# A change to a kernel

A Trainium2 kernel in Tile. Each change is traced through the code before it is run; then its result is given, and at the end why.

## The inputs

From the reference program:

~~~python
D_MODEL = 1024
BATCH = 1
SEQ = 256
DEPTH = 2
HEAD_DIM = 64
ROPE_THETA = 10000.0
SWA_HEADS = 16
SWA_KV_HEADS = 4
SWA_WINDOW = 128
SWA_BLOCK = 128
SWA_Q = SWA_HEADS * HEAD_DIM
SWA_KV = SWA_KV_HEADS * HEAD_DIM
SWA_IN = SWA_Q + 2 * SWA_KV
NSA_HEADS = 16
NSA_KV_HEADS = 4
CMP_LEN = 32
CMP_STRIDE = 16
CMP_HIDDEN = 256
SEL_BLOCK = 64
SEL_TOPN = 16
NSA_WINDOW = 512
NSA_QCHUNK = 32
SEL_FORCE = 1e4
NSA_Q = NSA_HEADS * HEAD_DIM
NSA_KV = NSA_KV_HEADS * HEAD_DIM
NSA_IN = NSA_Q + 6 * NSA_KV + 3 * NSA_HEADS
D_FF = 3584
N_EXPERTS = 8
TOP_K = 2
DN_ALPHA = (2 * DEPTH) ** 0.25
DN_BETA = (8 * DEPTH) ** -0.25
LN_EPS = 1e-5
NEG_INF = -1e30
N_EVEN = (DEPTH + 1) // 2
N_ODD = DEPTH // 2
kernel_name = 'hybrid_swa_sink_nsa_moe_deepnorm'
~~~

The reference program's inputs, by name, type and shape:

~~~text
x: float32 [1, 256, 1024]
a_w_in: float32 [1, 1024, 1536]
a_w_out: float32 [1, 1024, 1024]
a_sinks: float32 [1, 16]
b_w_in: float32 [1, 1024, 2608]
b_w_out: float32 [1, 1024, 1024]
b_cmp_pos_k: float32 [1, 32, 64]
b_cmp_pos_v: float32 [1, 32, 64]
b_cmp_k_w1: float32 [1, 2048, 256]
b_cmp_k_w2: float32 [1, 256, 64]
b_cmp_v_w1: float32 [1, 2048, 256]
b_cmp_v_w2: float32 [1, 256, 64]
ffn_w_gate: float32 [1, 1024, 3584]
ffn_w_up: float32 [1, 1024, 3584]
ffn_w_down: float32 [1, 3584, 1024]
moe_router: float32 [1, 1024, 8]
moe_w_gate: float32 [1, 8, 1024, 3584]
moe_w_up: float32 [1, 8, 1024, 3584]
moe_w_down: float32 [1, 8, 3584, 1024]
ln_gain: float32 [2, 2, 1024]
ln_bias: float32 [2, 2, 1024]
~~~

## The kernel

This version passes the check below. Parts that the changes do not touch are left out, as marked.

~~~python
from contextlib import ExitStack
import numpy as np
import concourse.bass as bass
import concourse.tile as tile
from concourse import mybir
from concourse._compat import with_exitstack
F32 = mybir.dt.float32
# ... lines 8 to 13 stand in the diff
P = 128
S = 256
NT = S // P
D = 1024
KT = D // P
HD = 64
NH = 16
NKV = 4
G = NH // NKV
DFF = 3584
FC = 512
NFC = DFF // FC
NE = 8
CMP_LEN = 32
CMP_STRIDE = 16
NCMP = (S - CMP_LEN) // CMP_STRIDE + 1
CP = 16
CMP_HID = 256
SWA_IN = 1536
NSA_IN = 2608
SCALE = HD ** -0.5
ALPHA = 4 ** 0.25
# ... lines 36 to 44 stand in the diff
    import ml_dtypes
    f32, bf16 = np.float32, ml_dtypes.bfloat16
    inv = f32(1.0) / (f32(10000.0) ** (np.arange(0, HD, 2, dtype=f32) / f32(HD)))
    ang = np.arange(S, dtype=f32)[:, None] * inv[None, :].astype(f32)
    cos, sin = np.cos(ang).astype(f32), np.sin(ang).astype(f32)
    rope = np.stack([np.concatenate([cos, cos], 1), np.concatenate([-sin, sin], 1)], 1)
    rope = np.concatenate([rope, rope * f32(SCALE)], 1)
    i, j = np.arange(P)[:, None], np.arange(P)[None, :]
    tri = np.where(j <= i, 0.0, NEG)
    upper = np.where(j > i, 0.0, NEG)
    masks = np.stack([np.concatenate([tri] * 4, 1),
                      np.concatenate([upper, tri] * 2, 1)], 1)
    eye = np.eye(P)
    before = (i < j) * 1.0
    bf = np.concatenate([eye, before, np.ones((P, P)), masks.reshape(P, -1)], 1)
# ... lines 60 to 66 stand in the diff
@with_exitstack
def trunk(ctx: ExitStack, tc: tile.TileContext, a, out, dbg=None):
    nc = tc.nc
    dbg = dbg or {}
    PE, ACT, DVE, POOL, SP = nc.tensor, nc.scalar, nc.vector, nc.gpsimd, nc.sync
    const = ctx.enter_context(tc.tile_pool(name="const", bufs=1))
    act = ctx.enter_context(tc.tile_pool(name="act", bufs=1))
    wts = ctx.enter_context(tc.tile_pool(name="wts", bufs=1))
    psum = ctx.enter_context(tc.tile_pool(name="psum", bufs=8, space=bass.MemoryType.PSUM))
    def bank(dtype=F32):
        return psum.tile([P, 512], dtype, name="ps", tag="ps")
    cbf = const.tile([P, 3 * P + 2 * 512], BF16, name="cbf")
# ... lines 79 to 88 stand in the diff
    def split(hi, lo, src):
        ACT.activation(hi, src, AF.Copy)
        DVE.tensor_tensor(lo, src, hi.bitcast(F32), op=OP.subtract)
    PART = 2048
    order, raws, ready = [], [], []
    state = {"loaded": 0, "ahead": RAW, "more": None, "there": 0, "grain": 1}
    def new_raw():
        pool, n = state["more"] or (None, 0)
        if state["there"] < n:
            state["there"] += 1
            return pool.tile([P, PART], F32, name="more", tag="more", bufs=n), 1
        return wts.tile([P, PART], F32, name="raw", tag="raw", bufs=RAW), 0
    def plan(src, exact=True, part=PART):
        kt, cols = src.shape[0] // P, src.shape[1]
        n = max(i for i in range(1, part // cols + 1) if kt % i == 0)
        for k0 in range(0, kt, n):
            order.append((src[k0 * P:(k0 + n) * P, :], n, cols, exact))
    def load():
        while state["loaded"] < len(order) and len(raws) < state["ahead"]:
            src, n, cols, exact = order[state["loaded"]]
            state["loaded"] += 1
            raw, there = new_raw()
            raw = raw[:, :n * cols].rearrange("p (k f) -> p k f", k=n)
            SP.dma_start(raw, src.rearrange("(k p) f -> p k f", p=P))
            raws.append((raw, exact, there))
    def feed():
        load()
        raw, exact, there = raws.pop(0)
        state["there"] -= there
        if exact:
            n, cols = raw.shape[1:]
            hi, lo = (wts.tile([P, PART], F32R, name=x, tag=x, bufs=LIVE)[:, :n * cols]
                      .rearrange("p (k f) -> p k f", k=n) for x in ("hi", "lo"))
            step = min(n, state["grain"])
            for k in range(0, n, step):
                split(hi[:, k:k + step, :], lo[:, k:k + step, :], raw[:, k:k + step, :])
            ready.append((hi, lo))
        else:
            ready.append((raw,))
        load()
    def take(count=1, spare=None):
        spare = max(0, LIVE - count) if spare is None else spare
        while (raws or state["loaded"] < len(order)) and len(ready) < count + spare:
            feed()
        parts = ready[:count]
        del ready[:count]
        return parts
    def mm3(ps, lhs, w, first, last):
        (xh, xl), (wh, wl) = lhs, w
        PE.matmul(ps, xh, wh, start=first, stop=False)
        PE.matmul(ps, xh, wl, start=False, stop=False)
        PE.matmul(ps, xl, wh, start=False, stop=last)
    def gemm(ps, T, part, k0, kt, cols=slice(None)):
        wh, wl = part
        for k in range(wh.shape[1]):
            mm3(ps, (T[0][:, k0 + k, :], T[1][:, k0 + k, :]), (wh[:, k, cols], wl[:, k, cols]),
                k0 + k == 0, k0 + k == kt - 1)
    def new_T():
        return tuple(act.tile([P, KT, P], F32R, name=n, tag=n, bufs=2) for n in ("Th", "Tl"))
    def transposed(src):
        T = new_T()
        for h in range(2):
            ps = bank().rearrange("p (k t) -> p k t", k=4)
            for k in range(4):
                PE.transpose(ps[:, k, :], src[:, (4 * h + k) * P:(4 * h + k + 1) * P], ident)
            split(T[0][:, 4 * h:4 * h + 4, :], T[1][:, 4 * h:4 * h + 4, :], ps)
        return T
    class Lazy(dict):
        def __init__(self, make):
            super().__init__()
            self.make = make
        def __missing__(self, t):
            self[t] = self.make(t)
            return self[t]
    def project(Ts, width, outs, whole=0):
        outs.update({t: bank()[:, :width] for t in range(NT)})
        k0 = 0
        if whole:
            Ts[0]
            parts = take(whole)
            for t in range(NT):
                for i, part in enumerate(parts):
                    gemm(outs[t], Ts[t], part, i * KT // whole, KT)
                    yield
        while not whole and k0 < KT:
            part, = take()
            for t in range(NT):
                gemm(outs[t], Ts[t], part, k0, KT)
                yield
            k0 += part[0].shape[1]
    def one(g):
        next(g, None)
        yield
    def after(n, g):
        for _ in range(n):
            yield
        yield from g
    def weave(main, *side):
        for _ in main:
            for g in side:
                next(g, None)
        return side
    def together(*gens):
        gens = list(gens)
        while gens:
            gens = [g for g in gens if next(g, gens) is not gens]
    def together_gen(*gens):
        gens = list(gens)
        while gens:
            gens = [g for g in gens if next(g, gens) is not gens]
            yield
    def run(*gens):
        for g in gens:
            yield from g
    class Norm:
# ... lines 204 to 210 stand in the diff
            self.gain, self.bias = gain, bias
            for dst, src in ((gain, a["ln_gain"]), (bias, a["ln_bias"])):
                ACT.dma_start(dst, src[i, j:j + 1, :].to_broadcast([P, D]))
        def load_raw(self):
            gb = wts.tile([P, PART], F32, name="raw", tag="raw", bufs=RAW)
            self.load(gb[:, :D], gb[:, D:])
# ... lines 217 to 234 stand in the diff
            if t == 1:
                Ts[0]
            self.apply(t)
    def out_half(oTs, norm, Ts):
        ps = [bank() for _ in range(NT)]
        parts = take(2, 1)
        for t in range(NT):
            for i, part in enumerate(parts):
                gemm(ps[t], oTs[t], part, i * KT // 2, KT)
            norm.add(t, 1, ps[t])
            norm.close(t, Ts)
    def keep(name, xs):
        if name in dbg:
            for t in range(NT):
                SP.dma_start(dbg[name][t * P:(t + 1) * P, :], xs[t])
    def rotate(pool, ps, t, n, scaled=0):
        A, B = (pool.tile([P, 8, HD], F32, name="rot", tag="pt", bufs=PT)[:, :n, :] for _ in range(2))
        H = HD // 2
        def tab(k, lo, hi):
            return rope[:, t, 2 * scaled + k, lo:hi].unsqueeze(1).to_broadcast([P, n, hi - lo])
        DVE.tensor_tensor(A, ps, tab(0, 0, HD), op=OP.mult)
        DVE.tensor_tensor(B[:, :, :H], ps[:, :, H:], tab(1, 0, H), op=OP.mult)
        DVE.tensor_tensor(B[:, :, H:], ps[:, :, :H], tab(1, H, HD), op=OP.mult)
        DVE.tensor_tensor(A, A, B, op=OP.add)
        return A
    def four_T(src):
        pb = bank().rearrange("p (k t) -> p k t", k=4)
        for g in range(4):
            PE.transpose(pb[:, g, :], src[:, g].rearrange("p a d -> p (a d)"), ident)
        return pb
    def queries(pool, dst, ps, t, gap=1):
        q = rotate(pool, ps.rearrange("p (h d) -> p h d", d=HD), t, 8, 1)
        qs = pool.tile([P, 8, 2, HD], F32R, name="qs", tag="p", bufs=PB)
        split(qs[:, :, 0, :], qs[:, :, 1, :], q)
        for _ in range(gap):
            yield
        for h in (0, 4):
            ACT.activation(dst[:, h:h + 4, :], four_T(qs[:, h:h + 4].bitcast(F32)), AF.Copy)
    def twice(k):
        return k.unsqueeze(2).to_broadcast([P, NKV, 2, HD])
    def keys(pool, hi, lo, ps, t):
        k = rotate(pool, ps, t, NKV)
        kd = pool.tile([P, 2, NKV, 2, HD], F32R, name="kd", tag="p", bufs=PB)
        split(kd[:, 0], kd[:, 1], twice(k))
        yield
# ... lines 280 to 291 left out
    def out_first(oTs, norm):
        ps, cur = [], []
        def add(j):
            if j == 0:
                ps.extend(bank() for _ in range(NT))
            if j % 4 == 0:
                cur[:] = take(1, 1 + j // 4)
            wh, wl = cur[0]
            for t in range(NT):
                mm3(ps[t], (oTs[t][0][:, j, :], oTs[t][1][:, j, :]), (wh[:, j % 4, :], wl[:, j % 4, :]),
                    j == 0, j == KT - 1)
                if j == KT - 1:
                    norm.add(t, 0, ps[t])
        return add
    def pairs(units, oTs, norm):
        add = out_first(oTs, norm)
# ... lines 308 to 322 left out
    def plan_swiglu(w):
        back = None
        for wg, wu, wd in w:
            for c in range(NFC):
# ... lines 327 to 331 left out
                back = wd[f, :]
# ... lines 333 to 351 left out
    Ts = Lazy(lambda t: transposed(xs[t]))
# ... lines 353 to 363 left out
    with tc.tile_pool(name="swa", bufs=1) as pool:
        PT, PB = 6, 6
# ... lines 366 to 373 left out
        def unit(t, j):
            g, nk = j // 2, (t + 1) * P
            hs = slice(2 * j, 2 * j + 2)
            mx = pool.tile([P, 6, 2], F32, name="mx", bufs=6)
            p = pool.tile([P, 2, S], F32, name="p", tag="p2", bufs=5)[:, :, :nk]
            ps = bank()[:, :2 * nk]
            s = ps.rearrange("p (h k) -> p h k", h=2)
            PE.matmul(ps, identb, (mask_band if t else mask_tri)[:, :2 * nk], start=True, stop=False,
                      skip_group_check=True)
            for i in range(2):
                for part in range(2):
                    PE.matmul(s[:, i, :], qT[t][:, 2 * j + i, :], kT[:, part, g, :nk], start=False,
                              stop=i == 1 and part == 1, skip_group_check=True)
            DVE.tensor_reduce(mx[:, 0, :], s, axis=AX.X, op=OP.max, negate=True)
            DVE.tensor_tensor(mx[:, 1, :], mx[:, 0, :], nsink[:, 1, hs], op=OP.min)
            for i in range(2):
                ACT.activation(p[:, i, :], s[:, i, :], AF.Exp, bias=mx[:, 1, i:i + 1], accum_out=mx[:, 4, i:i + 1])
            yield
            DVE.tensor_tensor(mx[:, 2, :], mx[:, 1, :], nsink[:, 0, hs], op=OP.add)
            ACT.activation(mx[:, 3, :], mx[:, 2, :], AF.Exp)
            DVE.tensor_tensor(mx[:, 5, :], mx[:, 3, :], mx[:, 4, :], op=OP.add)
            DVE.reciprocal(mx[:, 5, :], mx[:, 5, :])
            for i in range(2):
                DVE.tensor_scalar(p[:, i, :], p[:, i, :], mx[:, 5, i:i + 1], None, op0=OP.mult)
            yield
            pb = bank()[:, :2 * nk]
            for k in range(t + 1):
                for i in range(2):
                    n = 2 * k + i
                    PE.transpose(pb[:, n * P:(n + 1) * P], p[:, i, k * P:(k + 1) * P], ident)
            pt = pool.tile([P, 2 * S], F32, name="pt", tag="pt", bufs=PT)[:, :2 * nk]
            ACT.activation(pt, pb, AF.Copy)
            yield
            po = bank()
            for k in range(t + 1):
                for i in range(2):
                    n = 2 * k + i
                    PE.matmul(po[i * HD:(i + 1) * HD, :P], v[:, k, g, :], pt[:, n * P:(n + 1) * P],
                              start=k == 0, stop=k == t, skip_group_check=True)
            split(oTs[t][0][:, j, :], oTs[t][1][:, j, :], po[:, :P])
        ps_kv, ps_q = {}, [{}, {}]
        for _ in project(Ts, 512, ps_kv, 4):
            pass
        together(*weave(project(Ts, 512, ps_q[0]), run(*(keys_values(ps_kv[t], t) for t in range(NT)))))
        oTs = Lazy(lambda t: new_T())
        norm = Norm(xs, 0, 0).load_raw()
        att = pairs(lambda j: [unit(0, j), unit(1, j)], oTs, norm)
# ... lines 421 to 430 stand in the diff
            if whole:
                parts = take(2)
                for t in range(n):
                    for i, part in enumerate(parts):
                        gemm(ps[t], Ts[t], part, i * KT // 2, KT)
            else:
                for i in range(2):
                    part, = take()
                    for t in range(n):
                        gemm(ps[t], Ts[t], part, i * KT // 2, KT)
        def down(c, hTs, ys, last, between=None):
            def add(t, i, part):
                for k in range(2):
                    for o in range(2):
                        mm3(ys[t][o], (hTs[t][0][:, 2 * i + k, :], hTs[t][1][:, 2 * i + k, :]),
                            (part[0][:, k, o * 512:(o + 1) * 512], part[1][:, k, o * 512:(o + 1) * 512]),
                            c == 0 and i + k == 0, c == NFC - 1 and i + k == 2)
            if last is None:
                for i in range(2):
                    part, = take()
                    for t in range(n):
                        add(t, i, part)
                    if i == 0 and between:
                        between()
            else:
                if between:
                    between()
                parts = take(2)
                for t in range(n):
                    for i, part in enumerate(parts):
                        add(t, i, part)
                    last(t, ys[t])
        back = None
        for job, (Ts, follow, last) in enumerate(jobs):
            ys = None
            for c in range(NFC):
                gs = [bank() for _ in range(n)]
                gate_up(gs, Ts, c == 0)
                hs = []
                for t in range(n):
                    h = pool.tile([P, FC], F32, name="h", bufs=n + 1)
                    ACT.activation(h, gs[t], AF.Silu)
                    hs.append(h)
                us = [bank() for _ in range(n)]
                gate_up(us, Ts, False)
                for t in range(n):
                    DVE.tensor_tensor(hs[t], hs[t], us[t], op=OP.mult)
                hTs = []
                def turn():
                    for t in range(n):
                        ps = bank().rearrange("p (k t) -> p k t", k=4)
                        for k in range(4):
                            PE.transpose(ps[:, k, :], hs[t][:, k * P:(k + 1) * P], ident)
                        hT = [pool.tile([P, 4, P], F32R, name=x, tag=x, bufs=hbufs) for x in ("hTh", "hTl")]
                        split(hT[0], hT[1], ps)
                        hTs.append(hT)
                if back:
                    back(turn)
                else:
                    turn()
                if ys is None:
                    ys = [[bank() for _ in range(2)] for _ in range(n)]
                follow(c)
                back = (lambda between=None, c=c, hTs=hTs, ys=ys, last=last:
                        down(c, hTs, ys, last if c == NFC - 1 else None, between))
# ... lines 496 to 510 stand in the diff
        posT = pool.tile([P, 2, CMP_LEN // 2], F32, name="posT")
        posn = pool.tile([CMP_LEN // 2, 2, P], F32, name="posn")
        for k, pos in enumerate(("b_cmp_pos_k", "b_cmp_pos_v")):
            ACT.dma_start(posn[:, k, :], a[pos][0].rearrange("(k s) d -> k (s d)", s=2))
        wk2 = pool.tile([P, 2, 2, HD], F32, name="wk2")
        wv2 = pool.tile([P, 2, HD], F32, name="wv2")
        for e in range(2):
            ACT.dma_start(wk2[:, :, e, :], a["b_cmp_k_w2"][0].rearrange("(k p) d -> p k d", p=P))
        ACT.dma_start(wv2, a["b_cmp_v_w2"][0].rearrange("(k p) d -> p k d", p=P))
        gate = pool.tile([P, NT, NH, 3], F32, name="gate")
        kT = pool.tile([P, 2, NKV, 2, S], F32R, name="kT")
        v = pool.tile([P, NT, 2, NKV, HD], F32, name="v")
        qT = [pool.tile([P, NH, P], F32R, name=f"qT{t}") for t in range(NT)]
        kcc = pool.tile([P, NKV, 2, CP], F32R, name="kcc")
        vcc = pool.tile([P, 2, 4, 2, HD], F32, name="vcc")
        cT = [pool.tile([P, NKV, S], F32, name="cT", tag="p", bufs=PB) for _ in range(2)]
        def blocks_in(ps, t):
            ps = ps.rearrange("p (h d) -> p h d", d=HD)
            ds = []
            for k in range(2):
                src = rotate(pool, ps[:, :NKV, :], t, NKV) if k == 0 else ps[:, NKV:, :]
                d = pool.tile([P, NKV, 2, HD], F32, name="d", tag="pt", bufs=PT)
                ACT.activation(d, twice(src), AF.Copy)
                ds.append(d)
            yield
            for k in range(2):
                (ACT.copy if k else DVE.tensor_copy)(cT[k][:, :, t * P:(t + 1) * P], four_T(ds[k]))
        def compress():
            C = NKV * CP
            pb = bank()
            for k in range(2):
                PE.transpose(pb[:, k * 16:(k + 1) * 16], posn[:, k, :], ident[:16, :16])
            DVE.tensor_copy(posT, pb[:, :32].rearrange("p (a b) -> p a b", a=2))
            hc = bank().rearrange("p (k h) -> p k h", k=2)[:C]
            Xs = []
            for k in range(2):
                X = pool.tile([P, CMP_LEN // 2, NKV, CP], F32, name="X", tag="p", bufs=PB)
                POOL.memset(X[:, CMP_LEN // 4:, :, NCMP:], 0.0)
                for s in range(2):
                    rows = slice(s * HD, (s + 1) * HD)
                    for hf in range(2):
                        n, ls = CP - hf, slice(hf * 8, (hf + 1) * 8)
                        src = cT[k][rows].rearrange("p g (c l) -> p g l c", l=CMP_STRIDE)[:, :, s::2, hf:]
                        DVE.tensor_tensor(
                            X[rows, ls, :, :n].rearrange("p l g c -> p g l c"), src[:, :, :, :n],
# ... lines 556 to 651 left out
        def unit(t, j, heads):
# ... lines 653 to 669 left out
            for i in range(n):
                for br in range(2):
                    ACT.activation(p[:, i, br, :], s[:, i, br, :], AF.Exp, bias=mx[:, 0, i, br:br + 1],
                                   accum_out=mx[:, 1, i, br:br + 1])
            yield
            DVE.reciprocal(mx[:, 2], mx[:, 1])
            DVE.tensor_tensor(mx[:, 2], mx[:, 2], gate[:, t, hs, 1:3], op=OP.mult)
            for i in range(n):
                for br in range(2):
                    DVE.tensor_scalar(p[:, i, br, :], p[:, i, br, :], mx[:, 2, i, br:br + 1], None, op0=OP.mult)
            yield
            steps = [(i, br, k) for k in range(t + 1) for br in range(2) for i in range(n)]
            pb = bank()
            for m, (i, br, k) in enumerate(steps):
                PE.transpose(pb[:, m * P:(m + 1) * P], p[:, i, br, k * P:(k + 1) * P], ident)
            pt = pool.tile([P, 512], F32, name="pt", tag="pt", bufs=PT)
            ACT.activation(pt, pb, AF.Copy)
            yield
            if heads[0] == 0:
                sums[t, j] = bank()[:, :P]
            po = sums[t, j]
            for m, (i, br, k) in enumerate(steps):
                h = heads[i]
                PE.matmul(po[h * HD:(h + 1) * HD, :], v[:, k, br, g, :], pt[:, m * P:(m + 1) * P],
                          start=k + br == 0, stop=False, skip_group_check=True)
            if heads[-1] == 1:
                PE.matmul(po, vcc[:, j // 4, j % 4].rearrange("p e d -> p (e d)"), pcT[:, t, j // 4, :], start=False,
                          stop=True, skip_group_check=True)
                split(oTs[t][0][:, j, :], oTs[t][1][:, j, :], po)
        ps = [{} for _ in range(6)]
        for _ in project(Ts, 512, ps[0], 2):
            pass
        comp = compress()
        together(*weave(project(Ts, 512, ps[1]), run(*(blocks_in(ps[0][t], t) for t in range(NT)), one(comp))))
        together(*weave(project(Ts, 280, ps[2]), run(one(comp), *(selected(ps[1][t], t) for t in range(NT)))))
        next(comp)
        together(*weave(project(Ts, 280, ps[3]), run(*(window(ps[2][t], t) for t in range(NT)))))
        next(comp)
        together(*weave(project(Ts, 512, ps[4]), run(one(comp), *(window_gates(ps[3][t], t) for t in range(NT)), one(comp))))
        oTs = Lazy(lambda t: new_T())
        norm = Norm(xs, 1, 0).load_raw()
        att = pairs(lambda j: [unit(1, j, (0,)), unit(1, j, (1,)), unit(0, j, (0, 1))], oTs, norm)
        rest = weave(project(Ts, 512, ps[5]),
                     run(one(comp), *(queries(pool, qT[t][:, 0:8, :], ps[4][t], t) for t in range(NT))), after(3, att))
        together(compressed(0), *rest,
# ... lines 715 to 772 stand in the diff
    most = moe.tile([P, 1], F32, name="most")
# ... lines 774 to 855 stand in the diff
    for t in range(NT):
        for h in range(2):
            norm.stats(t, h)
        norm.apply(t)
        SP.dma_start(out[0, t * P:(t + 1) * P, :], acc[t])
_INS = ["x", "a_w_in", "a_w_out", "a_sinks", "b_w_in", "b_w_out", "b_cmp_pos_k", "b_cmp_pos_v",
        "b_cmp_k_w1", "b_cmp_k_w2", "b_cmp_v_w1", "b_cmp_v_w2", "ffn_w_gate", "ffn_w_up", "ffn_w_down",
        "moe_router", "moe_w_gate", "moe_w_up", "moe_w_down", "ln_gain", "ln_bias"]
def kernel(**inputs):
    import concourse.bacc as _bacc
    from concourse.bass_utils import run_bass_kernel_spmd as _run
    nc = _bacc.Bacc("TRN2", target_bir_lowering=False, num_devices=1)
    given = {n: np.ascontiguousarray(inputs[n]) for n in _INS}
    given.update(constants())
    arrays, aps = {}, {}
# ... lines 871 to 873 left out
    out = nc.dram_tensor("out_0", (1, S, D), F32, kind="ExternalOutput").ap()
# ... lines 875 to 878 left out
~~~

## The check

Each version is built for the chip and then run in the instruction-level simulator with its race detector on. The run must end, and the outputs must be finite and agree with the reference within bounds. A version can fail by a data race, a semaphore race, a deadlock, NaN or inf, wrong values, a read of memory that it has not written, or a refusal by the build. The simulator fills memory that was never written with NaN and refuses most reads of bytes that still belong to an earlier tile. Tile gives a tile its slot at its first write; tiles of one tag take their slots in the order in which the code first writes them, while other ready work may be reordered; a deadlock over slots is found when the kernel is built.

## Change 1, to the kernel above

~~~diff
--- before.py
+++ after.py
@@ -8,6 +8,7 @@
 F32R = mybir.dt.float32r
 BF16 = mybir.dt.bfloat16
 I32 = mybir.dt.int32
+U32 = mybir.dt.uint32
 AF = mybir.ActivationFunctionType
 OP = mybir.AluOpType
 AX = mybir.AxisListType
@@ -36,9 +37,9 @@
 EPS = 1e-5
 NEG = -1e30
 CAP = 128
-RAW = 5
+RAW = 6
 LIVE = 3
-MORE = 4
+MORE = 6
 LAG = 3
 GRAIN = 8
 def constants():
@@ -60,7 +61,7 @@
     c = np.arange(CP)[None, :]
     seen = ((CMP_STRIDE * c + CMP_LEN - 1 <= np.arange(S)[:, None]) & (c < NCMP)) * 1.0
     cmp_mask = np.stack([np.where(seen > 0, 0.0, NEG), seen], 1)
-    fl = np.concatenate([eye, np.broadcast_to(j, (P, P)), np.broadcast_to(np.arange(NE)[None, :], (P, NE)),
+    fl = np.concatenate([eye, np.broadcast_to(j + 1, (P, P)), np.broadcast_to(np.arange(NE)[None, :], (P, NE)),
                          np.full((P, 1), -0.5), (i // CP == np.arange(8)[None, :]) * 1.0], 1)
     return {"rope": rope.astype(f32), "cbf": bf.astype(bf16), "cf": fl.astype(f32),
             "cmask": cmp_mask.astype(f32)}
@@ -79,10 +80,10 @@
     cf = const.tile([P, 2 * P + NE + 9], F32, name="cf")
     rope = const.tile([P, NT, 4, HD], F32, name="rope")
     cmask = const.tile([P, NT, 2, CP], F32, name="cmask")
-    xs = [act.tile([P, D], F32, name="x", tag="x", bufs=4) for _ in range(NT)]
+    xs = [act.tile([P, D], F32, name=f"x{t}") for t in range(NT)]
     SP.dma_start(cf[:, :P], a["cf"][:, :P])
     SP.dma_start(xs[0], a["x"][0, :P, :])
-    ident, iota, iota8, mhalf, own = (
+    ident, iota1, iota8, mhalf, own = (
         cf[:, :P], cf[:, P:2 * P], cf[:, 2 * P:2 * P + NE], cf[:, 2 * P + NE:2 * P + NE + 1], cf[:, 2 * P + NE + 1:])
     identb, before, ones = cbf[:, :P], cbf[:, P:2 * P], cbf[:, 2 * P:3 * P]
     mask_tri, mask_band = (cbf[:, 3 * P + 512 * k:3 * P + 512 * (k + 1)] for k in range(2))
@@ -204,7 +205,6 @@
         def __init__(self, xs, i, j):
             self.xs = xs
             self.at = i, j
-            self.pre = [act.tile([P, D], F32, name="x", tag="x", bufs=4) for _ in range(NT)]
             self.st = [act.tile([P, 2, 6], F32, name="st", bufs=2) for _ in range(NT)]
         def load(self, gain, bias):
             i, j = self.at
@@ -217,18 +217,21 @@
             return self
         def add(self, t, h, ps):
             s = slice(h * 512, (h + 1) * 512)
-            DVE.scalar_tensor_tensor(self.pre[t][:, s], self.xs[t][:, s], ALPHA, ps, op0=OP.mult, op1=OP.add)
+            DVE.scalar_tensor_tensor(self.xs[t][:, s], self.xs[t][:, s], ALPHA, ps, op0=OP.mult, op1=OP.add)
             self.stats(t, h)
         def stats(self, t, h):
-            DVE.bn_stats(self.st[t][:, h, :], self.pre[t][:, h * 512:(h + 1) * 512])
-        def apply(self, t):
+            DVE.bn_stats(self.st[t][:, h, :], self.xs[t][:, h * 512:(h + 1) * 512])
+        def moments(self, t):
             mv = act.tile([P, 4], F32, name="mv", bufs=2)
             DVE.bn_aggr(mv[:, 0:2], self.st[t])
             DVE.tensor_scalar_add(mv[:, 2:3], mv[:, 1:2], EPS)
             POOL.tensor_tensor(mv[:, 3:4], mv[:, 2:3], mhalf, op=OP.pow)
+            return mv
+        def apply(self, t):
+            mv = self.moments(t)
             for h in range(2):
                 s = slice(h * 512, (h + 1) * 512)
-                v = self.pre[t][:, s]
+                v = self.xs[t][:, s]
                 DVE.scalar_tensor_tensor(v, v, mv[:, 0:1], self.gain[:, s], op0=OP.subtract, op1=OP.mult)
                 DVE.scalar_tensor_tensor(v, v, mv[:, 3:4], self.bias[:, s], op0=OP.mult, op1=OP.add)
         def close(self, t, Ts):
@@ -421,10 +424,8 @@
         rest = weave(project(Ts, 512, ps_q[1]),
                      run(*(queries(pool, qT[t][:, 0:8, :], ps_q[0][t], t) for t in range(NT))), after(2, att))
         together(*rest, *(after(t, queries(pool, qT[t][:, 8:16, :], ps_q[1][t], t, 3)) for t in range(NT)))
-    x1 = norm.pre
-    Ts = Lazy(lambda t: transposed(x1[t]))
+    Ts = Lazy(lambda t: transposed(xs[t]))
     out_half(oTs, norm, Ts)
-    xs = x1
     keep("x1", xs)
     def swiglu(pool, jobs, n, hbufs):
         def gate_up(ps, Ts, whole):
@@ -496,15 +497,21 @@
         back()
     with tc.tile_pool(name="ffn", bufs=1) as pool:
         norm = Norm(xs, 0, 1).load_raw()
-        x2 = norm.pre
-        Tb = Lazy(lambda t: transposed(x2[t]))
+        Tb = Lazy(lambda t: transposed(xs[t]))
         def add_ffn(t, ys):
             for o in range(2):
                 norm.add(t, o, ys[o])
             norm.close(t, Tb)
         swiglu(pool, [(Ts, lambda c: None, add_ffn)], NT, 2 * NT)
-    xs, Ts = norm.pre, Tb
+    Ts = Tb
     keep("x2", xs)
+    rt = const.tile([P, KT, NE], F32, name="rt")
+    gbT = const.tile([P, 2, KT], F32, name="gbT")
+    zeros = const.tile([P, P], BF16, name="zeros")
+    POOL.memset(zeros, 0.0)
+    ACT.dma_start(rt, a["moe_router"][0].rearrange("(k p) e -> p k e", p=P))
+    for k, v in enumerate(("ln_gain", "ln_bias")):
+        ACT.dma_start(gbT[:, k, :], a[v][1, 0, :].rearrange("(k p) -> p k", p=P))
     SP.dma_start(cmask, a["cmask"].rearrange("(t p) k c -> p t k c", p=P))
     with tc.tile_pool(name="nsa", bufs=1) as pool:
         PT, PB = 8, 4
@@ -715,58 +722,204 @@
                  *(after(t, queries(pool, qT[t][:, 8:16, :], ps[5][t], t, 3)) for t in range(NT)),
                  after(7, compressed(1)))
     moe = ctx.enter_context(tc.tile_pool(name="moe", bufs=1))
-    state.update(more=(moe, MORE), ahead=RAW + MORE, grain=GRAIN)
-    x3 = norm.pre
-    Ts = Lazy(lambda t: transposed(x3[t]))
-    out_half(oTs, norm, Ts)
-    xs = x3
+    state.update(more=(moe, MORE), ahead=RAW + MORE)
+    top, hot, w2t, slot = (moe.tile([P, NT] + n, F32, name=name) for name, n in (
+        ("top", [8]), ("hot", [2, NE]), ("w2t", [4]), ("slot", [NE])))
+    gates = moe.tile([P, NT, NE, 3], BF16, name="gates")
+    gate = moe.tile([P, NT, 2, NE], F32, name="gate")
+    idx = moe.tile([P, NT, 8], U32, name="idx")
+    asg = moe.tile([P, NT, NE], F32, name="asg")
+    asb = moe.tile([P, NT, NE], BF16, name="asb")
+    x3p = [moe.tile([P, 3, D], BF16, name=f"x3p{t}") for t in range(NT)]
+    zs, yTs, logits = {}, {}, {}
+    def centre(t, mv):
+        zs[t] = act.tile([P, D], F32, name="z", tag="Th", bufs=2)
+        for h in range(2):
+            s = slice(h * 512, (h + 1) * 512)
+            DVE.tensor_scalar(zs[t][:, s], xs[t][:, s], mv[:, 0:1], mv[:, 3:4], op0=OP.subtract, op1=OP.mult)
+    def turn(t):
+        yT = yTs[t] = act.tile([P, KT, P], F32, name="yT", tag="Tl", bufs=2)
+        for h in range(2):
+            ps = bank().rearrange("p (k t) -> p k t", k=4)
+            for k in range(4):
+                PE.transpose(ps[:, k, :], zs[t][:, (4 * h + k) * P:(4 * h + k + 1) * P], ident)
+            for k in range(4):
+                i = 4 * h + k
+                if t and h:
+                    DVE.tensor_scalar(yT[:, i, :], ps[:, k, :], gbT[:, 0, i:i + 1], gbT[:, 1, i:i + 1],
+                                      op0=OP.mult, op1=OP.add)
+                else:
+                    ACT.activation(yT[:, i, :], ps[:, k, :], AF.Identity, scale=gbT[:, 0, i:i + 1],
+                                   bias=gbT[:, 1, i:i + 1])
+    def router(t):
+        logits[t] = bank()[:, :NE]
+        for k in range(KT):
+            PE.matmul(logits[t], yTs[t][:, k, :], rt[:, k, :], start=k == 0, stop=k == KT - 1)
+    def top2(t):
+        DVE.max(top[:, t], logits[t])
+        DVE.max_index(idx[:, t], top[:, t], logits[t])
+        DVE.tensor_tensor(hot[:, t], iota8.unsqueeze(1).to_broadcast([P, 2, NE]),
+                          idx[:, t, :2].unsqueeze(2).to_broadcast([P, 2, NE]), op=OP.is_equal)
+        DVE.tensor_tensor(asb[:, t], hot[:, t, 0], hot[:, t, 1], op=OP.add)
+        DVE.tensor_tensor(asg[:, t], hot[:, t, 0], hot[:, t, 1], op=OP.add)
+    def place(t):
+        ps = bank()[:, :NE]
+        for k in range(t):
+            PE.matmul(ps, ones, asb[:, k, :], start=k == 0, stop=False)
+        PE.matmul(ps, before, asb[:, t, :], start=t == 0, stop=True)
+        DVE.scalar_tensor_tensor(slot[:, t], ps, 1.0, asg[:, t], op0=OP.add, op1=OP.mult)
+    def share(t):
+        d, e, f, r = (w2t[:, t, k:k + 1] for k in range(4))
+        DVE.tensor_tensor(d, top[:, t, 1:2], top[:, t, 0:1], op=OP.subtract)
+        ACT.activation(e, d, AF.Exp)
+        DVE.tensor_scalar_add(f, e, 1.0)
+        DVE.reciprocal(f, f)
+        DVE.tensor_tensor(r, e, f, op=OP.mult)
+        g, rest = gate[:, t, 0], gate[:, t, 1]
+        DVE.tensor_scalar(g, hot[:, t, 0], f, None, op0=OP.mult)
+        DVE.scalar_tensor_tensor(g, hot[:, t, 1], r, g, op0=OP.mult, op1=OP.add)
+        DVE.tensor_copy(gates[:, t, :, 0], g)
+        DVE.tensor_tensor(rest, g, gates[:, t, :, 0], op=OP.subtract)
+        DVE.tensor_copy(gates[:, t, :, 1], rest)
+        DVE.tensor_tensor(gates[:, t, :, 2], rest, gates[:, t, :, 1], op=OP.subtract)
+    def natural(t):
+        for h in range(2):
+            s = slice(h * 512, (h + 1) * 512)
+            for x, y, op in ((zs[t], norm.gain, OP.mult), (xs[t], norm.bias, OP.add)):
+                (POOL if t > h else DVE).tensor_tensor(xs[t][:, s], x[:, s], y[:, s], op=op)
+            ACT.activation(x3p[t][:, 0, s], xs[t][:, s], AF.Copy)
+    def rest(t, h, k):
+        s = slice(h * 512, (h + 1) * 512)
+        if k == 0:
+            DVE.tensor_tensor(zs[t][:, s], xs[t][:, s], x3p[t][:, 0, s], op=OP.subtract)
+            ACT.activation(x3p[t][:, 1, s], zs[t][:, s], AF.Copy)
+        else:
+            DVE.tensor_tensor(x3p[t][:, 2, s], zs[t][:, s], x3p[t][:, 1, s], op=OP.subtract)
+    class Expert:
+        def __init__(self, slot_e, gate_e):
+            self.slot, self.gate = slot_e, gate_e
+            self.banks = {}
+        def cover(self):
+            for h in range(2):
+                self.banks[h] = bank()
+                PE.matmul(self.banks[h], zeros, cbf[:, :512], start=True, stop=False, skip_group_check=True)
+        def gather(self):
+            pick = moe.tile([P, NT, CAP], BF16, name="pick", bufs=2)
+            self.T = new_T()
+            def choose(t):
+                DVE.tensor_scalar(pick[:, t, :], iota1, self.slot(t), None, op0=OP.is_equal)
+            def product(ps, h, k, part, t, **how):
+                f = slice((4 * h + k) * P, (4 * h + k + 1) * P)
+                PE.matmul(ps[:, k * P:(k + 1) * P], x3p[t][:, part, f], pick[:, t, :], **how)
+            choose(0)
+            if self.banks:
+                yield
+                for h in range(2):
+                    for part in range(3):
+                        for k in range(4):
+                            product(self.banks[h], h, k, part, 0, start=False, stop=False, skip_group_check=True)
+                    if h == 0:
+                        yield
+            choose(1)
+            if self.banks:
+                yield
+            for h in range(2):
+                if self.banks:
+                    ps = self.banks[h]
+                    for part in range(3):
+                        for k in range(4):
+                            product(ps, h, k, part, 1, start=False, stop=part == 2, skip_group_check=True)
+                else:
+                    ps = bank()
+                    for k in range(4):
+                        for part in range(3):
+                            for t in range(NT):
+                                product(ps, h, k, part, t, start=part + t == 0, stop=part + t == 3)
+                split(*(x[:, 4 * h:4 * h + 4, :] for x in self.T), ps.rearrange("p (k s) -> p k s", k=4))
+                yield
+            if self.banks:
+                yield
+                yield
+            ps = bank(BF16)
+            for t in range(NT):
+                PE.transpose(ps[:, t * P:(t + 1) * P], pick[:, t, :], identb)
+            self.back = moe.tile([P, NT, P], F32R, name="back", bufs=2)
+            ACT.activation(self.back, ps[:, :NT * P].rearrange("p (t q) -> p t q", t=NT), AF.Copy)
+            ps = bank()
+            for t in range(NT):
+                PE.matmul(ps[:, :3], pick[:, t, :], self.gate(t), start=t == 0, stop=t == NT - 1)
+            self.share = moe.tile([P, 1], F32, name="share", bufs=2)
+            DVE.tensor_reduce(self.share, ps[:, :3], axis=AX.X, op=OP.add)
+        def combine(self, _, ys):
+            yh, yl = (act.tile([P, D], F32R, name=x, tag=x, bufs=2) for x in ("Th", "Tl"))
+            for o, y in enumerate(ys):
+                s = slice(o * 512, (o + 1) * 512)
+                ACT.activation(yh[:, s], y, AF.Identity, scale=self.share)
+                DVE.scalar_tensor_tensor(yl[:, s], y, self.share, yh[:, s].bitcast(F32), op0=OP.mult, op1=OP.subtract)
+            for o in range(2):
+                s = slice(o * 512, (o + 1) * 512)
+                for t in range(NT):
+                    ps = bank()
+                    PE.matmul(ps, self.back[:, t, :], yh[:, s], start=True, stop=False)
+                    PE.matmul(ps, self.back[:, t, :], yl[:, s], start=False, stop=True)
+                    DVE.tensor_tensor(acc[t][:, s], acc[t][:, s], ps, op=OP.add)
+    experts = [Expert(lambda t, e=e: slot[:, t, e:e + 1], lambda t, e=e: gates[:, t, e, :])
+               for e in range(dbg.get("experts", NE))]
+    class Coming:
+        def __init__(self, e, steps):
+            self.e, self.steps = e, steps
+        def __getitem__(self, t):
+            next(self.steps, None)
+            return self.e.T
+        def finish(self):
+            for _ in self.steps:
+                pass
+    coming = [Coming(x, x.gather()) for x in experts]
+    ps = [bank() for _ in range(NT)]
+    parts = take(2, 1)
+    for i, part in enumerate(parts):
+        gemm(ps[0], oTs[0], part, i * KT // 2, KT)
+    with tc.manual_schedule(engines={PE.engine, DVE.engine, POOL.engine, ACT.engine}):
+        norm.add(0, 1, ps[0])
+        centre(0, norm.moments(0))
+        gemm(ps[1], oTs[1], parts[0], 0, KT)
+        gemm(ps[1], oTs[1], [x[:, :2] for x in parts[1]], 4, KT)
+        turn(0)
+        gemm(ps[1], oTs[1], [x[:, 2:] for x in parts[1]], 6, KT)
+        natural(0)
+        experts[0].cover()
+        router(0)
+        norm.add(1, 1, ps[1])
+        mv = norm.moments(1)
+        rest(0, 0, 0)
+        centre(1, mv)
+        rest(0, 1, 0)
+        top2(0)
+        turn(1)
+        place(0)
+        next(coming[0].steps)
+        rest(0, 0, 1)
+        rest(0, 1, 1)
+        natural(1)
+        router(1)
+        next(coming[0].steps)
+        rest(1, 0, 0)
+        rest(1, 1, 0)
+        top2(1)
+        place(1)
+        next(coming[0].steps)
+        rest(1, 0, 1)
+        rest(1, 1, 1)
+        feed()
+        next(coming[0].steps)
+        next(coming[0].steps)
+        feed()
+        for t in range(NT):
+            share(t)
     keep("x3", xs)
     if dbg.get("stop") == "x3":
         return
-    rt = moe.tile([P, KT, NE], F32, name="rt")
-    rt2 = moe.tile([P, KT, 2, NE], F32R, name="rt2")
-    ACT.dma_start(rt, a["moe_router"][0].rearrange("(k p) e -> p k e", p=P))
-    split(rt2[:, :, 0, :], rt2[:, :, 1, :], rt)
-    lg = moe.tile([P, NT, NE], F32, name="lg")
-    for t in range(NT):
-        ps = bank()
-        for k in range(KT):
-            for part in range(2):
-                PE.matmul(ps[:, :2 * NE], Ts[t][part][:, k, :], rt2[:, k].rearrange("p a e -> p (a e)"),
-                          start=k + part == 0, stop=k + part == KT)
-        low = moe.tile([P, NE], F32, name="low", bufs=2)
-        DVE.tensor_copy(low, ps[:, NE:2 * NE])
-        DVE.tensor_tensor(lg[:, t, :], ps[:, :NE], low, op=OP.add)
-    def b8(x):
-        return x.unsqueeze(2).to_broadcast([P, NT, NE])
-    io = iota8.unsqueeze(1).to_broadcast([P, NT, NE])
-    top = moe.tile([P, 2, NT], F32, name="top")
-    hot = moe.tile([P, 2, NT, NE], F32, name="hot")
-    tmp = moe.tile([P, NT, NE], F32, name="tmp")
-    idx = moe.tile([P, NT], F32, name="idx")
-    for k in range(2):
-        DVE.tensor_reduce(top[:, k, :], lg, axis=AX.X, op=OP.max)
-        DVE.tensor_tensor(tmp, lg, b8(top[:, k, :]), op=OP.is_lt)
-        DVE.scalar_tensor_tensor(tmp, tmp, 100.0, io, op0=OP.mult, op1=OP.add)
-        DVE.tensor_reduce(idx, tmp, axis=AX.X, op=OP.min)
-        DVE.tensor_tensor(hot[:, k], io, b8(idx), op=OP.is_equal)
-        if k == 0:
-            DVE.scalar_tensor_tensor(lg, hot[:, 0], -3e38, lg, op0=OP.mult, op1=OP.add)
-    w2t = moe.tile([P, 4, NT], F32, name="w2t")
-    DVE.tensor_tensor(w2t[:, 0, :], top[:, 1, :], top[:, 0, :], op=OP.subtract)
-    ACT.activation(w2t[:, 1, :], w2t[:, 0, :], AF.Exp)
-    asg = moe.tile([P, NT, NE], F32, name="asg")
-    asb = moe.tile([P, NT, NE], BF16, name="asb")
-    DVE.tensor_tensor(asb, hot[:, 0], hot[:, 1], op=OP.add)
-    DVE.tensor_tensor(asg, hot[:, 0], hot[:, 1], op=OP.add)
-    ps = bank()
-    slot = moe.tile([P, NT, NE], F32, name="slot")
-    PE.matmul(ps[:, 0:NE], before, asb[:, 0, :], start=True, stop=True)
-    PE.matmul(ps[:, NE:2 * NE], ones, asb[:, 0, :], start=True, stop=False, skip_group_check=True)
-    PE.matmul(ps[:, NE:2 * NE], before, asb[:, 1, :], start=False, stop=True, skip_group_check=True)
-    DVE.scalar_tensor_tensor(slot, ps[:, :2 * NE].rearrange("p (t e) -> p t e", t=NT), 1.0, asg,
-                             op0=OP.add, op1=OP.mult)
-    DVE.tensor_scalar_add(slot, slot, -1.0)
+    acc = xs
     ps = bank()
     for t in range(NT):
         PE.matmul(ps[:, :NE], ones, asb[:, t, :], start=t == 0, stop=t == NT - 1)
@@ -774,82 +927,35 @@
     count = moe.tile([P, 1], I32, name="count")
     DVE.tensor_reduce(most, ps[:, :NE], axis=AX.X, op=OP.max)
     DVE.tensor_copy(count, most)
-    xhl = [moe.tile([P, 2, D], F32R, name=f"xhl{t}") for t in range(NT)]
-    for t in range(NT):
-        split(xhl[t][:, 0, :], xhl[t][:, 1, :], xs[t])
-    gates = moe.tile([P, NT, NE], F32, name="gates")
-    DVE.tensor_scalar_add(w2t[:, 2, :], w2t[:, 1, :], 1.0)
-    DVE.reciprocal(w2t[:, 2, :], w2t[:, 2, :])
-    DVE.tensor_tensor(w2t[:, 3, :], w2t[:, 1, :], w2t[:, 2, :], op=OP.mult)
-    DVE.tensor_tensor(gates, hot[:, 0], b8(w2t[:, 2, :]), op=OP.mult)
-    DVE.tensor_tensor(tmp, hot[:, 1], b8(w2t[:, 3, :]), op=OP.mult)
-    DVE.tensor_tensor(gates, gates, tmp, op=OP.add)
     norm = Norm(xs, 1, 1)
-    acc = norm.pre
-    for t in range(NT):
-        ACT.activation(acc[t], xs[t], AF.Copy, scale=ALPHA)
-    norm.load(*(act.tile([P, D], F32, name="x", tag="x", bufs=4) for _ in range(2)))
-    class Expert:
-        def __init__(self, slot_e, gate_e):
-            self.slot, self.gate = slot_e, gate_e
-        def gather(self):
-            pick = moe.tile([P, NT, CAP], F32R, name="pick", bufs=2)
-            for t in range(NT):
-                DVE.tensor_scalar(pick[:, t, :], iota, self.slot(t), None, op0=OP.is_equal)
-            self.T = new_T()
-            for h in range(2):
-                for part in range(2):
-                    ps = bank().rearrange("p (k s) -> p k s", k=4)
-                    for k in range(4):
-                        f = slice((4 * h + k) * P, (4 * h + k + 1) * P)
-                        for t in range(NT):
-                            PE.matmul(ps[:, k, :], xhl[t][:, part, f], pick[:, t, :], start=t == 0, stop=t == NT - 1)
-                    (DVE.tensor_copy if part else ACT.copy)(self.T[part][:, 4 * h:4 * h + 4, :], ps)
-            ps = bank()
-            for t in range(NT):
-                PE.transpose(ps[:, t * P:(t + 1) * P], pick[:, t, :].bitcast(F32), ident)
-            self.back = moe.tile([P, NT, P], F32R, name="back", bufs=2)
-            ACT.activation(self.back, ps[:, :NT * P].rearrange("p (t q) -> p t q", t=NT), AF.Copy)
-            ps = bank()
-            for t in range(NT):
-                PE.matmul(ps[:, :1], pick[:, t, :].bitcast(F32), self.gate(t), start=t == 0, stop=t == NT - 1)
-            self.share = moe.tile([P, 1], F32, name="share", bufs=2)
-            DVE.tensor_copy(self.share, ps[:, :1])
-        def combine(self, _, ys):
-            parts = []
-            for y in ys:
-                yh, yl = (moe.tile([P, 512], F32R, name=x, tag=x, bufs=2) for x in ("yh", "yl"))
-                ACT.activation(yh, y, AF.Identity, scale=self.share)
-                DVE.scalar_tensor_tensor(yl, y, self.share, yh.bitcast(F32), op0=OP.mult, op1=OP.subtract)
-                parts.append((yh, yl))
-            for o, (yh, yl) in enumerate(parts):
-                s = slice(o * 512, (o + 1) * 512)
-                for t in range(NT):
-                    ps = bank()
-                    PE.matmul(ps, self.back[:, t, :], yh, start=True, stop=False)
-                    PE.matmul(ps, self.back[:, t, :], yl, start=False, stop=True)
-                    DVE.tensor_tensor(acc[t][:, s], acc[t][:, s], ps, op=OP.add)
-    experts = [Expert(lambda t, e=e: slot[:, t, e:e + 1], lambda t, e=e: gates[:, t, e:e + 1])
-               for e in range(dbg.get("experts", NE))]
-    experts[0].gather()
     def job(e):
         def follow(c):
+            if e + c == 0:
+                for t in range(NT):
+                    ACT.activation(acc[t], xs[t], AF.Copy, scale=ALPHA)
+                state["grain"] = GRAIN
             if c == NFC - 2 and e + 1 < len(experts):
-                experts[e + 1].gather()
-        return Lazy(lambda t: experts[e].T), follow, experts[e].combine
+                coming[e + 1].finish()
+            if c == NFC - 1 and e + 1 == len(experts):
+                gb = moe.tile([P, PART], F32, name="more", tag="more", bufs=MORE)
+                norm.load(gb[:, :D], gb[:, D:])
+                state["more"] = None
+        return coming[e], follow, experts[e].combine
     swiglu(moe, [job(e) for e in range(len(experts))], 1, 2)
     if dbg.get("over", True):
         over = nc.values_load(count[0:1, :], min_val=0, max_val=S)
         with tc.If(over > CAP):
             DVE.tensor_scalar_add(slot, slot, -float(CAP))
             with tc.For_i(0, NE, 1) as e:
-                own_e = moe.tile([P, 2, NT, 1], F32, name="own_e")
-                DVE.tensor_copy(own_e[:, 0], slot[:, :, bass.ds(e, 1)])
-                DVE.tensor_copy(own_e[:, 1], gates[:, :, bass.ds(e, 1)])
-                x = Expert(lambda t: own_e[:, 0, t, :], lambda t: own_e[:, 1, t, :])
-                x.gather()
+                own_e = moe.tile([P, NT, 1], F32, name="own_e")
+                own_g = moe.tile([P, NT, 1, 3], BF16, name="own_g")
+                DVE.tensor_copy(own_e, slot[:, :, bass.ds(e, 1)])
+                DVE.tensor_copy(own_g, gates[:, :, bass.ds(e, 1), :])
+                x = Expert(lambda t: own_e[:, t, :], lambda t: own_g[:, t, 0, :])
+                for _ in x.gather():
+                    pass
                 del order[:], raws[:], ready[:]
-                state.update(loaded=0, there=0)
+                state.update(loaded=0)
                 plan_swiglu([tuple(a[w][0, bass.ds(e, 1)].rearrange("a r c -> (a r) c")
                                    for w in ("moe_w_gate", "moe_w_up", "moe_w_down"))])
                 swiglu(moe, [(Lazy(lambda t: x.T), lambda c: None, x.combine)], 1, 2)
~~~

### Trace

1. The hunks in order.
- `U32` added. `RAW` 5→6, `MORE` 4→6: slot counts of tags "raw" and "more".
- `fl` column block becomes `j + 1`, renamed `iota1`.
- `xs` become two single tiles `x0`, `x1`. Tag "x" with 4 slots and `Norm.pre` are removed; the norms work in place; `moments` is split out of `apply`.
- `Ts`, `Tb` transpose `xs[t]` directly.
- New const tiles `rt`, `gbT`, `zeros`; three new ACT DMAs.
- The MoE head is rewritten: `zs` in tag "Th", `yT` in tag "Tl", `x3p` as three bf16 parts, `max`/`max_index` routing, `Expert.cover` with two PSUM banks, `gather` as a generator, a `manual_schedule` block.
- `combine` takes `yh`, `yl` from tags "Th"/"Tl". `acc = xs`; the last gain and bias go to a "more" slot. The overflow branch gets `own_g`.

2. In-place norm: can `add` overwrite `xs[t]` before a lazy `transposed(xs[t])` reads it? In both attention layers `project(Ts, 512, ..., whole)` touches `Ts[0]` and `Ts[1]` before any `norm.add`. In the FFN, `gate_up(gs, Ts, c == 0)` builds `Ts[1]` at c=0, while `add_ffn` runs after c=6. `Tb[0]` is forced by `if t == 1: Ts[0]`, after `apply(0)`. Every read precedes the overwrite in trace order, and Tile tracks the WAR on each tile.

3. The `gbT` load. `gbT` is `[P, 2, KT]` fp32. The line is `ACT.dma_start(gbT[:, k, :], a[v][1, 0, :].rearrange("(k p) -> p k", p=P))`. The source is a contiguous row of 1024 floats; element (p, k) lies at k·128+p. The pattern is dim 0 step 1 count 128, last dim step 128 count 8. The last dim is therefore not contiguous: each run is one 4-byte element, 1024 runs per DMA, 64 per engine with 16 engines.

4. Is that legal? The Trainium skill page "DMA: Bandwidth & Descriptors" states that a strided last dim lowers to one descriptor per element and advises rearranging so that the last dim is contiguous. Its hard limit, 65,535 descriptors per engine, is far above 64. The other printed DMAs all keep a contiguous last dim: `rt` has runs of 8 floats (`(k p) e -> p k e`), `wk2` and `wv2` runs of 64. For the same need, a vector across partitions, the existing code loads `posn` with contiguous `(s d)` rows and turns it with `PE.transpose` into `posT`. The new line passes no option for an element-wise pattern. The Trainium skill does not say whether the builder accepts it unasked. The suspicion stays open, at build time.

5. Slots of "Th"/"Tl", 2 each, `[P, D]` fp32 = 4 KiB, the same as `[P, KT, P]`. On entry `oTs[0]`, `oTs[1]` hold both. `zs[0]` takes the slot of `oTs[0]` hi, whose last reader is the `gemm(ps[0], ...)` before the block. `yT[0]` follows likewise. `zs[1]` needs `oTs[1]` hi, last read by `gemm(..., 6, KT)`, issued before `centre(1, mv)`. `self.T` of expert 0 is first written by `split` in the fourth `next`; by then `rest(0, 1, 1)` and `router(0)` have been issued, so `zs[0]` and `yT[0]` can be released. No cycle.

6. Later trips. Expert e+1's `T` is written during job e, by `coming[e + 1].finish()` at c=5; `Coming.__getitem__` advances expert e's own generator, one step per `Ts[t]` access, two per `gate_up`. For e=1 the first `gate_up` access happens only in job 1; `coming[1].finish()` at c=5 of job 0 writes `T1` into the slot of `zs[1]`/`yT[1]`. `combine(0)` runs inside `back(turn)` at c=0 of job 1 and needs the slot of `T0`, last read at c=6 of job 0: free. `T2` at c=5 of job 1 takes the slot `yh0` gave back. `combine(7)` takes the slot of `T7` or `yh6`, both finished. The order holds.

7. Expert 0's generator with banks. Yields: after `choose(0)` (1), after h=0 products (2), after h=1 products and `choose(1)` (3), two splits (4, 5), then 6, 7. The block calls `next` five times. Reads against writes: `choose(0)` follows `place(0)`; the t=0 products read `x3p[0][:, 2]`, written by `rest(0, 0, 1)` and `rest(0, 1, 1)` before the second `next`; t=1 products follow `rest(1, 1, 1)`. The whole `gate_up` at c=0 takes yields 6 and 7; the third access runs the tail, which reads `gates`, written by `share(t)` earlier.

8. Accumulation bits. `cover` does `PE.matmul(bank, zeros, cbf[:, :512], start=True)`: 128×512 zeros with every bit set; `cbf[:, :512]` is finite bf16 (eye, before, ones, mask), so 0·(−1e30) is zero. All later products have `start=False` and add. Without banks, group k starts at `part + t == 0` after group k−1 has ended; the Trainium skill page "PSUM — Partial Sum Buffer" states that a starting matmul clears bits and leaves data, so earlier columns survive. The stop at `part + t == 3` is the last product (2, 1).

9. PSUM count in the block: `ps[0]`, `ps[1]`, two `turn` banks, two cover banks, logits, `place`: at most 8, and `ps[0]` is released after `norm.add(0, 1, ...)`. No shortage.

10. Slot arithmetic. `slot = (prefix + 1) * asg` against `iota1` = 1..128; unassigned gives 0 and matches nothing. In overflow, `slot − 128` maps 129→1; 128→0. `split part` reconstruction: `x3p` parts 0, 1, 2 sum to `xs` within bf16³ precision; `zs` is overwritten by `rest` only after `natural` and `turn` read it. `share` sums three bf16 parts of the gate.

11. Operand legality. `top2` reads one tensor from PSUM each in `max` and `max_index`. `is_equal` compares fp32 `iota8` with U32 `idx` 0..7, converted exactly. POOL in `natural` touches only SBUF. `bank(BF16)` receives a bf16 transpose with even, aligned runs of 128.

12. `acc = xs`: scaling by `ALPHA` at `e + c == 0` follows all `rest` reads and precedes `combine(0)`. At the `gb` allocation (job 7, c=6) at most a few "more" raws remain unconsumed, and the loads are exhausted or nearly so, so a slot frees.

13. Space per partition: tag "x" −8 KiB, raw +8 KiB, `zeros`, `rt`, `gbT` under 1 KiB in the attention phases; in MoE, "more" +16 KiB, `x3p` 12 against `xhl` 16, `yh`/`yl` −8, `pick` −1: about +3 KiB. The full total cannot be formed from the printed lines.

14. Weighing. Slot order, PSUM bits, first writes and routing close on printed lines. Three items remain, all at build: the element-strided `gbT` DMA, which is met first in trace order and is the only printed DMA with a non-contiguous last dim; the `manual_schedule` block; and SBUF growth. The forecast is a refusal by the build at the `gbT` load, with a pass as the next likeliest result.

Verdict before the run: the build refuses it (chance of passing: 40 in 100).

### Result

The version passed the check.

## Why change 1 passed

A near version read memory that it had not written, or went out of bounds:

~~~text
RuntimeError: Attempt to read data for sbuf tensor x3p0_4576 (id: 518) accessed memory that's potentially conflicting with
  - kT_2923 (line 528, id: 328)
~~~

From that version to this one:

~~~diff
--- before.py
+++ after.py
@@ -814,4 +814,5 @@
             choose(0)
             if self.banks:
+                yield
                 for h in range(2):
                     for part in range(3):
@@ -836,4 +837,7 @@
                                 product(ps, h, k, part, t, start=part + t == 0, stop=part + t == 3)
                 split(*(x[:, 4 * h:4 * h + 4, :] for x in self.T), ps.rearrange("p (k s) -> p k s", k=4))
+                yield
+            if self.banks:
+                yield
                 yield
             ps = bank(BF16)
@@ -894,17 +898,20 @@
         turn(1)
         place(0)
+        next(coming[0].steps)
+        rest(0, 0, 1)
+        rest(0, 1, 1)
         natural(1)
         router(1)
         next(coming[0].steps)
-        rest(0, 0, 1)
-        rest(0, 1, 1)
         rest(1, 0, 0)
         rest(1, 1, 0)
-        rest(1, 0, 1)
-        rest(1, 1, 1)
         top2(1)
         place(1)
         next(coming[0].steps)
+        rest(1, 0, 1)
+        rest(1, 1, 1)
         feed()
+        next(coming[0].steps)
+        next(coming[0].steps)
         feed()
         for t in range(NT):
~~~

The riskiest read is `x3p[0][:, 2]`. The t=0 products of expert 0 loop `for part in range(3)`, and only `rest(0, h, 1)` writes part 2. The rule comes from the code: a generator's instructions are traced where `next` is called, and a read depends only on writes traced before it.

In this version the `yield` after `choose(0)` ends the first `next(coming[0].steps)`. `rest(0, 0, 1)` and `rest(0, 1, 1)` follow, and the second `next` traces the h=0 products. The t=1 products come in the fourth and fifth `next`, after `rest(1, 0, 1)` and `rest(1, 1, 1)`.

The near version lacked that `yield`. Its first `next` ran `choose(0)` and the h=0 products together, ahead of `rest(0, 0, 1)`. Columns 0 to 511 of part 2 were unwritten. The message says those bytes of `x3p0_4576` conflicted with `kT_2923`, an earlier attention tile whose pool had closed. It names no instruction. Parts 0 and 1 were already written by `natural(0)`, `rest(0, 0, 0)` and `rest(0, 1, 0)`, so the h=0 products of part 2 are the only reads of `x3p[0]` traced ahead of their writer.

The `gbT` load built and ran. The Trainium skill page "DMA: Bandwidth & Descriptors" states that a strided last dim lowers to one descriptor per element. Here 1024 elements over 16 engines give 64 each plus the semaphore descriptor, far under 65,535. Its cost and result on a chip: not run.

The trace in hindsight. Step 14 went wrong; the facts of step 4 hold, but its suspicion had no support. Step 4 wrote "The new line passes no option for an element-wise pattern" and kept the suspicion open. Step 14 then forecast "a refusal by the build at the `gbT` load".

No printed line or page shows such an option or such a refusal; both were assumed. The DMA page describes how the pattern lowers and advises rearranging it, and it names no refusal. Step 4 had itself found 64 descriptors per engine far below the limit of 65,535. That `posn` reaches `posT` by a transpose shows another route, not a rule.

With slots, PSUM bits and first writes closed on printed lines, the evidence pointed to a pass. Step 7 counted the five `next` calls correctly and closed the `x3p[0][:, 2]` read, but step 14 did not rank it as the riskiest access. The recounts of steps 3, 7 and 13 hold.

To carry over. When a generator is stepped by hand with `next`, number its yields and check that every part of a tile read in a step has its writer traced before that `next` or earlier in the same step. A DMA with a strided last dim is to be checked for its descriptor count per engine; advice to rearrange it is by itself no ground for forecasting a refusal.
